# A change to a kernel

A Trainium2 kernel in Tile. Each change is traced through the code before it is run; then its result is given, and at the end why.

## The inputs

From the reference program:

~~~python
D_MODEL = 1024
BATCH = 1
SEQ = 256
DEPTH = 2
GRID_W = 64
Q_BLOCK = 128
HEAD_DIM = 64
ROPE_THETA = 10000.0
EPS = 1e-6
NEG_INF = -1e30
A_HEADS = 8
A_KV_HEADS = 2
B_HEADS = 8
B_BRANCHES = ((128, 1), (512, 4), (2048, 16))
NUM_BUCKETS = 32
REL_MAX_DISTANCE = 1024
C_HEADS = 16
C_Q_RANK = 256
C_KV_RANK = 128
C_NOPE_DIM = 64
C_ROPE_DIM = 32
C_V_DIM = 64
D_FF = 4 * D_MODEL
A_Q_W = A_HEADS * HEAD_DIM
A_KV_W = A_KV_HEADS * HEAD_DIM
B_W = B_HEADS * HEAD_DIM
AB_IN_W = A_Q_W + 2 * A_KV_W + 3 * B_W
AB_OUT_IN = A_Q_W + B_W
C_DOWN_W = C_Q_RANK + C_KV_RANK + C_ROPE_DIM
C_QK_DIM = C_NOPE_DIM + C_ROPE_DIM
C_OUT_IN = C_HEADS * C_V_DIM
N_EVEN = (DEPTH + 1) // 2
N_ODD = DEPTH // 2
kernel_name = "hybrid_gqa_dilated_mla_encoder"
_drawn_inputs = setup_inputs
def setup_inputs(seed: int = 0) -> dict:
    key = jax.random.key(seed)
    ks = jax.random.split(key, 20)
    f32 = jnp.float32
    def w(k, shape, fan_in):
        return jax.random.normal(k, shape, f32) * (fan_in ** -0.5)
    def g(k, shape):
        return 1.0 + 0.02 * jax.random.normal(k, shape, f32)
    return {
        "x": jax.random.normal(ks[0], (BATCH, SEQ, D_MODEL), f32),
        "norm_mix_g": g(ks[1], (DEPTH, D_MODEL)),
        "norm_mlp_g": g(ks[2], (DEPTH, D_MODEL)),
        "ab_w_in": w(ks[3], (N_EVEN, D_MODEL, AB_IN_W), D_MODEL),
        "a_q_norm_g": g(ks[4], (N_EVEN, HEAD_DIM)),
        "a_k_norm_g": g(ks[5], (N_EVEN, HEAD_DIM)),
        "ab_w_out": w(ks[6], (N_EVEN, AB_OUT_IN, D_MODEL), AB_OUT_IN),
        "rel_bias": 0.2 * jax.random.normal(ks[7], (NUM_BUCKETS, B_HEADS), f32),
        "c_w_down": w(ks[8], (N_ODD, D_MODEL, C_DOWN_W), D_MODEL),
        "c_q_norm_g": g(ks[9], (N_ODD, C_Q_RANK)),
        "c_kv_norm_g": g(ks[10], (N_ODD, C_KV_RANK)),
        "c_w_uq": w(ks[11], (N_ODD, C_Q_RANK, C_HEADS * C_QK_DIM), C_Q_RANK),
        "c_w_ukv": w(ks[12], (N_ODD, C_KV_RANK, C_HEADS * (C_NOPE_DIM + C_V_DIM)), C_KV_RANK),
        "c_w_out": w(ks[13], (N_ODD, C_OUT_IN, D_MODEL), C_OUT_IN),
        "mlp_w1": w(ks[14], (DEPTH, D_MODEL, D_FF), D_MODEL),
        "mlp_w2": w(ks[15], (DEPTH, D_FF, D_MODEL), D_FF),
        "final_norm_g": g(ks[16], (D_MODEL,)),
    }
def setup_inputs(seed=0):
    import zlib
    import numpy as np
    out = dict(_drawn_inputs(seed))
    spreads = {}
    factors = {'norm_mix_g': 7.994,
     'a_q_norm_g': 8.0,
     'a_k_norm_g': 8.0,
     'c_q_norm_g': 8.0,
     'c_kv_norm_g': 8.0,
     'final_norm_g': 2.841}
    for name, (base, spread) in spreads.items():
        noise = np.random.default_rng([zlib.crc32(name.encode()), seed]).standard_normal(out[name].shape)
        drawn = base * np.exp(spread * noise) if base else spread * noise
        out[name] = __import__('jax').numpy.asarray(drawn.astype(out[name].dtype))
    for name, factor in factors.items():
        out[name] = (out[name] * factor).astype(out[name].dtype)
    return out
~~~

## The kernel

This version passes the check below. Parts that the changes do not touch are left out, as marked.

~~~python
import math
from contextlib import ExitStack
from itertools import chain
import numpy as np
import concourse.bass as bass
import concourse.tile as tile
from concourse import mybir
from concourse._compat import with_exitstack
F32 = mybir.dt.float32
F32R = mybir.dt.float32r
BF16 = mybir.dt.bfloat16
AF = mybir.ActivationFunctionType
OP = mybir.AluOpType
AX = mybir.AxisListType
PSUM = bass.MemoryType.PSUM
DRAM = bass.MemoryType.DRAM
P = 128
D = 1024
S = 256
NT = S // P
KT = D // P
GRID_W = 64
EPS = 1e-6
NEG = -1e30
HA = 8
HB = 8
HC = 16
DFF = 4096
CW = 2048
BRANCHES = ((128, 1), (512, 4), (2048, 16))
# ... lines 31 to 37 stand in the diff
N_K = 1024
def shape_constants():
    f = np.float32
    def inv_freq(dim):
        return np.power(f(10000.0), -np.arange(0, dim, 2, dtype=f) / f(dim), dtype=f)
    row = np.repeat(np.arange(S // GRID_W, dtype=f), GRID_W)
    col = np.tile(np.arange(GRID_W, dtype=f), S // GRID_W)
    ang = np.concatenate([row[:, None] * inv_freq(32)[None], col[:, None] * inv_freq(32)[None]], 1)
    cosa, sina = np.cos(ang, dtype=f), np.sin(ang, dtype=f)
    cosa = np.concatenate([cosa, cosa], 1)
    sina = np.concatenate([-sina, sina], 1)
    angc = np.arange(S, dtype=f)[:, None] * inv_freq(32)[None]
    cosc, sinc = np.cos(angc, dtype=f), np.sin(angc, dtype=f)
    cosc = np.concatenate([cosc, cosc], 1).T
    sinc = np.concatenate([-sinc, sinc], 1).T
    c = np.zeros((P, N_K), f)
    for t in range(NT):
        rows = slice(t * P, (t + 1) * P)
        c[:, K_COSA + 64 * t:K_COSA + 64 * t + 64] = cosa[rows]
        c[:, K_SINA + 64 * t:K_SINA + 64 * t + 64] = sina[rows]
# ... lines 58 to 60 left out
    c[:, K_KR:K_KR + S] = np.concatenate([sinc, sinc, cosc, cosc], 0)
    c[:, K_ID:K_ID + P] = np.eye(P, dtype=f)
    c[:, K_FLIP:K_FLIP + P] = np.eye(P, dtype=f)[::-1]
    d = np.arange(-(S - 1), S)
    nb = NUM_BUCKETS // 2
    exact = nb // 2
    n = np.abs(d)
    nf = np.maximum(n, 1).astype(f)
    large = exact + (np.log(nf / f(exact)) / f(math.log(REL_MAX_DISTANCE / exact))
                     * f(nb - exact)).astype(np.int32)
    bucket = np.where(d > 0, nb, 0) + np.where(n < exact, n, np.minimum(large, nb - 1))
# ... lines 72 to 74 left out
    oh = np.zeros((NUM_BUCKETS + 1, 2 * S), f)
    oh[bucket, np.arange(len(d))] = 1.0
# ... lines 77 to 93 left out
RAW_BUFS, W_BUFS, LEAD = 3, 8, 4
N_SPIN = 9
SHARE_AB = (0, 2, 1, 0, 0, 1, 2, 2)
SHARE_C = (1, 1, 2, 1, 1, 2) + (1,) * 10
SIDE_STEPS = (1, 1, 2, 1, 1, 1, 1, 1, 1)
ORDER = weight_chunks()
N_CH = len(ORDER)
def pack_weights(ab_w_in, ab_w_out, c_w_down, c_w_uq, c_w_ukv, c_w_out, mlp_w1, mlp_w2):
# ... lines 102 to 107 left out
    kva, qb, kb, vb = win[:, 512:768], win[:, 768:1280], win[:, 1280:1792], win[:, 1792:2304]
    wout = np.concatenate([wout[:512][perm], wout[512:]], 0)
    kr = c_w_down[0][:, 384:]
    krs = np.concatenate([kr[:, 16:], kr[:, :16]], 1)
    down = np.concatenate([c_w_down[0][:, :384], krs, krs, kr, kr], 1)
    uq = c_w_uq[0].reshape(256, HC, 96)
    uq = np.concatenate([uq, uq[:, :, 80:96], uq[:, :, 64:80]], 2).reshape(256, HC * 128)
    ukv = c_w_ukv[0].reshape(128, HC, 2, 64).transpose(0, 2, 1, 3).reshape(128, 2048)
    out = np.zeros((N_CH, P, CW), np.float32)
    for i, (name, j) in enumerate(ORDER):
        if name == "qA":
            a = kmajor(qa[512 * j:512 * j + 512])
        elif name == "kvA":
            a = kmajor(kva)
        elif name == "qkB":
            half, which = divmod(j, 2)
            a = kmajor((qb, kb)[which][:, 256 * half:256 * half + 256])
        elif name == "vB":
# ... lines 126 to 134 left out
        elif name == "ukv":
            a = ukv
        elif name.startswith("w1"):
            a = kmajor(mlp_w1[int(name[3])][:, 256 * j:256 * j + 256])
        else:
            a = kmajor(mlp_w2[int(name[3])][256 * j:256 * j + 256])
# ... lines 141 to 147 stand in the diff
    ap = ctx.enter_context(tc.tile_pool(name="ap", bufs=1))
    sp = ctx.enter_context(tc.tile_pool(name="sp", bufs=4))
    ps = ctx.enter_context(tc.tile_pool(name="ps", bufs=1, space=PSUM))
    dp = ctx.enter_context(tc.tile_pool(name="dp", bufs=1, space=DRAM))
    def psum(tag, bufs):
        return ps.tile([P, 512], F32, name=tag, tag=tag, bufs=bufs)
    def mm_bank():
        return psum("mm", 4)
    def s_bank():
        return psum("s", 2)
    def t_bank():
        return psum("o", 2)
    def o_bank():
        return psum("o", 2)
    def small(n, bufs=4):
        return sp.tile([P, n], F32, name=f"sm{n}", tag=f"sm{n}", bufs=bufs)
    def work():
        return sp.tile([P, 512], F32, name="work", tag="work", bufs=5)
    def halves(z):
        return z.rearrange("p (m t) -> p m t", m=2)
    raws, parts, done = {}, {}, set()
    at = {"take": 0, "piece": 0, "quarter": 0}
    def load(i, pieces=1):
        if i >= N_CH:
            return
        raws[i] = wp.tile([P, CW], F32, name="raw", tag="raw", bufs=RAW_BUFS)
        for q in range(pieces):
            s = slice(q * CW // pieces, (q + 1) * CW // pieces)
            nc.sync.dma_start(raws[i][:, s], wall[i, :, s])
    def split_piece():
        i, q = divmod(at["piece"], 4)
        n = 2 if i >= 5 else 1
        at["piece"] += n
        if q % 2 == 0:
            parts[i, q // 2] = [wp.tile([P, CW // 2], F32R, name=z, tag=z, bufs=W_BUFS) for z in ("whi", "wlo")]
# ... lines 183 to 192 stand in the diff
            if p >= 4 * N_CH or p >= at["quarter"] + LEAD:
                return
            if p % 4 == 0 and p // 4 >= 4 and p // 4 - 4 not in done:
                return
            split_piece()
    def quarter(n=2):
        at["quarter"] += 1
        pump(n)
    def take(name, j, n, whole=True):
        i = at["take"]
        assert ORDER[i] == (name, j), (ORDER[i], name, j)
        at["take"] += 1
        while whole and at["piece"] < 4 * i + 4:
            split_piece()
        def operand(k, c=slice(None)):
            half, kk = divmod(k, n // 2)
            return tuple(z.rearrange("p (k c) -> p k c", k=n // 2)[:, kk, c] for z in parts[i, half])
        return i, operand
    ALL = slice(None)
    def cols(i, n=P):
        return slice(i * n, i * n + n)
    def mm3(out, a, b, first, last):
        (ah, al), (bh, bl) = a, b
        nc.tensor.matmul(out, ah, bh, start=first, stop=False)
        nc.tensor.matmul(out, ah, bl, start=False, stop=False)
        return nc.tensor.matmul(out, al, bh, start=False, stop=last)
    def pair(z, *idx):
        return z[0][idx], z[1][idx]
# ... lines 221 to 259 stand in the diff
        else:
            m = mhalf[:, :n]
        nc.gpsimd.tensor_tensor(y, u, m, op=OP.pow)
        nc.gpsimd.tensor_tensor(z, y, y, op=OP.mult)
# ... lines 264 to 277 stand in the diff
            dg = sp.tile([P, P], F32, name="dg", tag="dg", bufs=4)
            nc.vector.tensor_scalar(dg, ident, columns(t), None, op0=OP.mult)
            nc.tensor.matmul(bank[:, which * S + t * P:which * S + t * P + P], ones, dg, start=True, stop=True)
    def attention(heads, fill, dst):
        n = len(heads)
        sb, prob, sums, pts = {}, {}, {}, {}
        def scores(h):
            if h < n:
                sb[h] = s_bank()
                heads[h]["scores"](sb[h])
        def maxima(h):
            if h < n:
                prob[h] = sp.tile([P, NT, S], F32, name="prob", tag="prob", bufs=3)
                sums[h] = small(2)
                heads[h]["max"](h, sb[h], prob[h])
        def exps(h):
            if h < n:
                heads[h]["exp"](h, sb.pop(h), prob[h], sums[h])
        def norm(h):
            if h < n:
                r = small(2)
                nc.vector.reciprocal(r, sums[h])
                for i in range(NT):
                    nc.vector.tensor_scalar(prob[h][:, i], prob[h][:, i], r[:, i:i + 1], None, op0=OP.mult)
# ... lines 302 to 319 left out
        for h in range(n):
            flipped = heads[h]["flip"]
            pt = t_bank()
# ... lines 323 to 327 left out
            pts[h] = sp.tile([P, 512], F32, name="pts", tag="pts", bufs=3)
# ... lines 329 to 345 left out
    def scaled_softmax(scale, nscale):
# ... lines 347 to 351 left out
        def ex(h, sb, p, l):
            for i in range(NT):
                nc.scalar.activation(p[:, i], sb[:, cols(i, S)], AF.Exp, bias=nb[h][:, i:i + 1],
                                     scale=scale[:, i:i + 1], accum_out=l[:, i:i + 1])
        return {"max": mx, "exp": ex, "flip": False}
    def residual(acc, t, c, scale=None):
# ... lines 358 to 363 left out
    def turn(c, t, gbase):
        with tc.high_priority():
            pt = t_bank()
# ... lines 367 to 370 left out
            gv, pv = (z.rearrange("p (k t) -> p k t", k=4) for z in (gt, pt))
            nc.vector.tensor_tensor(gv, pv, g[:, gbase + 4 * c:gbase + 4 * c + 4][:, :, None].to_broadcast([P, 4, P]),
                                    op=OP.mult)
            hi, lo = hT[0][:, ks, cols(t)], hT[1][:, ks, cols(t)]
# ... lines 375 to 414 left out
    def mlp(l, final, store):
        h2, down_w = {}, {}
        acc = {}
        with tc.tile_pool(name=f"mlp{l}", bufs=3) as mp:
# ... lines 419 to 422 left out
            def activate(u, m, bank):
                if m == 0:
                    h2[u] = [mp.tile([P, 2, S], F32R, name=z, tag=z) for z in ("h2h", "h2l")]
                hi, lo = (z[:, m] for z in h2[u])
# ... lines 427 to 496 left out
            for t in range(NT):
                y = mp.tile([P, D], F32, name="y", tag="y", bufs=2)
                sq = small(4)
                def add(acc_part, lo, hi, t=t):
                    dst = xh[:, t, lo:hi]
                    nc.vector.scalar_tensor_tensor(dst, acc_part, rs2[:, t:t + 1], dst, op0=OP.mult, op1=OP.add)
# ... lines 503 to 513 left out
                u0, u1, a, r = (small(1) for _ in range(4))
                for q in range(2):
                    last = s_bank()
                    i, w = down_w[15]
                    lo = 512 + S * q
                    for k in range(2):
                        mm3(last[:, :S], tok(h2[15], k, t), w(k, slice(lo, lo + S)), k == 0, k == 1)
                    add(last[:, :S], lo, lo + S)
                    square(1 + q, lo, lo + S)
                    if q == 0:
                        nc.vector.tensor_tensor(u0, sq[:, 0:1], sq[:, 1:2], op=OP.add)
                        nc.vector.tensor_scalar(u0, u0, 1.0 / D, EPS, op0=OP.mult, op1=OP.add)
                mean = nc.vector.tensor_scalar(u1, sq[:, 2:3], 1.0 / D, u0, op0=OP.mult, op1=OP.add)
                nc.gpsimd.tensor_tensor(r, u1, mhalf[:, :1], op=OP.pow)
                with tc.issue_after(mean.ins):
                    gain(nc.vector, 512, D)
                nc.scalar.activation(y[:, :512], y[:, :512], AF.Copy, scale=r)
                nc.vector.scalar_tensor_tensor(a, r, u1, r, op0=OP.mult, op1=OP.mult)
                nc.vector.tensor_scalar(a, a, -0.5, 1.5, op0=OP.mult, op1=OP.add)
                nc.scalar.activation(y[:, :512], y[:, :512], AF.Copy, scale=a)
                nc.vector.tensor_scalar(y[:, 512:], y[:, 512:], r, a, op0=OP.mult, op1=OP.mult)
                nc.scalar.dma_start(store[cols(t), :512], y[:, :512])
                nc.sync.dma_start(store[cols(t), 512:], y[:, 512:])
    with tc.tile_pool(name="l0", bufs=1) as lp:
        qA = [lp.tile([P, 4, S], F32R, name=f"qA{s}") for s in range(2)]
        kdA = lp.tile([P, 2, S], F32R, name="kdA")
        klA = lp.tile([P, 2, S], F32R, name="klA")
        vA = lp.tile([P, NT, P], F32, name="vA")
        qB = [lp.tile([P, 4, S], F32R, name=f"qB{s}") for s in range(2)]
        kdB = lp.tile([P, HB, S], F32R, name="kdB")
        klB = lp.tile([P, HB, S], F32R, name="klB")
        vB = lp.tile([P, NT, 512], F32, name="vB")
        early = ap.tile([P, 5 * P], F32, name="early", tag="OT1")
        tab = early[:, :4 * P].rearrange("p (a t e) -> p a t e", a=4, t=NT)
        gaq = early[:, 4 * P:]
# ... lines 549 to 555 stand in the diff
        oh = sp.tile([P, 512], F32, name="oh", tag="prob", bufs=3)
        nc.vector.memset(rb, 1.0)
        for s in range(2):
            other = slice(64 - 64 * s, 128 - 64 * s)
            nc.gpsimd.memset(klA[other, s].bitcast(F32), 0.0)
            nc.gpsimd.memset(klB[other, s::2].bitcast(F32), 0.0)
# ... lines 562 to 602 stand in the diff
            nc.sync.dma_start(bias[j], bass.AP(tensor=line_d.tensor, offset=line_d.offset + 4 * S * j,
                                               ap=[[1, P], [2 * S, 2], [1, 3 * P]]))
        def rope_a(a, src, heads, i, t):
            b = work()
            v = src.rearrange("p (h e) -> p h e", e=64)
            av, bv = (z[:, :64 * heads].rearrange("p (h e) -> p h e", e=64) for z in (a, b))
            cs, sn = tab[:, i, t], tab[:, i + 1, t]
            nc.vector.tensor_tensor(av, v, cs[:, None, :].to_broadcast([P, heads, 64]), op=OP.mult)
            nc.vector.tensor_tensor(bv[:, :, 0:32], v[:, :, 32:64],
                                    sn[:, None, 0:32].to_broadcast([P, heads, 32]), op=OP.mult)
            nc.vector.tensor_tensor(bv[:, :, 32:64], v[:, :, 0:32],
                                    sn[:, None, 32:64].to_broadcast([P, heads, 32]), op=OP.mult)
            nc.vector.tensor_tensor(a, a, b[:, :64 * heads], op=OP.add)
        def stack(dst, src, col):
            for s in range(2):
                own, other = cols(s, 64), cols(1 - s, 64)
# ... lines 619 to 675 stand in the diff
            for s in range(2):
                own, other = cols(s, 64), cols(1 - s, 64)
# ... lines 678 to 687 stand in the diff
                    for k in range(4 * z, 4 * z + 4):
                        mm3(pb[:, cols(t, S)], tok(hT, k, t), w(k), k == 0, k == 7)
                    if t + z == 2:
                        done.add(i)
# ... lines 692 to 698 stand in the diff
                        mm3(kb[:, cols(m, S)], w(k, cols(m)), pair(hT, ALL, k), k == 0, k == 7)
                    if m + z == 2:
                        done.add(i)
                    if m == 1 and z == 0:
                        for t in range(NT):
# ... lines 704 to 710 stand in the diff
                                        q[:, t * S + m * P:t * S + m * P + P], flip)
            two = slice(2 * half, 2 * half + 2)
            stack(qB, halves(pt), (two, ALL))
            kf = work()
            nc.vector.tensor_tensor(halves(kf), halves(kb), rs_b[:, None, :].to_broadcast([P, 2, S]), op=OP.mult)
            for s in range(2):
                own, other = cols(s, 64), cols(1 - s, 64)
                hs = slice(4 * half + s, 4 * half + s + 3, 2)
                nc.scalar.copy(kdB[own, hs], halves(kf[own]))
                nc.vector.tensor_tensor(klB[own, hs], halves(kf[own]), kdB[own, hs].bitcast(F32), op=OP.subtract)
                nc.scalar.copy(kdB[other, hs], halves(kf[own]))
            yield
        def v_b():
            va = [mm_bank() for _ in range(NT)]
            for j in range(2):
                i, w = take("vB", j, 4)
                for k in range(4):
                    for t in range(NT):
                        mm3(va[t], tok(hT, 4 * j + k, t), w(k), j + k == 0, j * 4 + k == 7)
                    if k == 3:
                        done.add(i)
# ... lines 732 to 738 stand in the diff
                for i in range(NT):
                    o = sb[:, cols(i, S)]
                    nc.tensor.matmul(o, q[s][:, j, cols(order[i])], kd, start=True, stop=False)
                    nc.tensor.matmul(o, q[s][:, j, cols(order[i])], kl, start=False, stop=True)
            return f
        def head_a(h):
            j, s = divmod(h, 2)
            return {"scores": scores_two(qA, kdA[:, s], klA[:, s], s, j, (0, 1)),
                    "v": lambda c: vA[:, c, cols(s, 64)],
                    **scaled_softmax(fq[:, 2 * j + s], nfq[:, 2 * j + s])}
        def head_b(h):
            j, s = divmod(h, 2)
            nb = {}
            def mx(n, sb, p):
                m, nb[0] = small(2), small(2)
                for i in range(NT):
                    nc.vector.tensor_tensor_reduce(
                        out=p[:, i], in0=sb[:, cols(i, S)], in1=bias[j][:, s, i * P:i * P + S],
                        op0=OP.add, op1=OP.max, scale=1.0, scalar=-3.0e38, accum_out=m[:, i:i + 1])
                nc.vector.tensor_scalar(nb[0], m, -1.0, None, op0=OP.mult)
                if s == 1 and j < 2:
                    load_bias(j + 2)
            def ex(n, sb, p, l):
                for i in range(NT):
                    nc.scalar.activation(p[:, i], p[:, i], AF.Exp, bias=nb[0][:, i:i + 1],
# ... lines 764 to 774 stand in the diff
        fl = filler()
        phase = [0]
        def fill(h, part):
            if phase[0] == 0:
                n = 1 if h < 7 else 100
            else:
                n = SHARE_AB[h - 8] if part == 0 and h < 16 else 0
            if h < 0:
                n = 1
            for _ in range(n):
                r = next(fl, None)
                if r == "second":
                    phase[0] = 1
# ... lines 788 to 802 stand in the diff
    out_second("outA", OT, oacc, G_MLP)
    mlp(0, False, None)
    with tc.tile_pool(name="l1", bufs=1) as lp:
        cqT = [lp.tile([P, 2, S], F32R, name=f"cqT{i}") for i in range(2)]
        ckT = [lp.tile([P, S], F32R, name=f"ckT{i}") for i in range(2)]
        qT = lp.tile([P, HC, S], F32, name="qT")
        kT = lp.tile([P, HC, S], F32, name="kT")
        vC = lp.tile([P, NT, D], F32, name="vC")
        kra = lp.tile([P, S], F32, name="kra")
        both = lp.tile([P, 2 * NT], F32, name="both")
        sc, nsc = both[:, :NT], both[:, NT:]
        OT = [ap.tile([P, KT, S], F32R, name=f"OT{i}", tag=f"OT{i}") for i in range(2)]
        M_CK, M_CQ0, M_CQ1, M_KR = 2, 0, 1, 3
        pd = {M_CK: s_bank(), M_CQ0: s_bank(), M_CQ1: mm_bank(), M_KR: mm_bank()}
        order = (M_CK, M_CQ0, M_CQ1, M_KR)
        sqs = sp.tile([P, 2, S], F32, name="sqs", tag="prob", bufs=3)
        ckg = sp.tile([P, 2, S], F32, name="ckg", tag="prob", bufs=3)
        def after_down(m):
            v = pd[m][:, :S]
            if m == M_KR:
                nc.scalar.copy(kra, v)
            elif m == M_CK:
                nc.scalar.activation(ckg[:, 0], v, AF.Copy, scale=g[:, G_CKV:G_CKV + 1])
                nc.scalar.activation(ckg[:, 1], v, AF.Square)
            else:
                gc = g[:, G_CQ + m:G_CQ + m + 1]
                nc.scalar.activation(cqT[0][:, m], v, AF.Copy, scale=gc)
                nc.vector.scalar_tensor_tensor(cqT[1][:, m], v, gc, cqT[0][:, m].bitcast(F32),
                                               op0=OP.mult, op1=OP.subtract)
                nc.scalar.activation(sqs[:, m], v, AF.Square)
        u1 = mean_square("c")
        for j in range(2):
            i, w = take("down", j, 4)
            for n, m in enumerate(order):
                for k in range(4):
                    kk = 4 * j + k
# ... lines 839 to 845 left out
        def latent():
# ... lines 847 to 852 left out
            uu, eu, f = small(6), small(2), small(6)
# ... lines 854 to 874 left out
        def q_up(j):
            i, w = take("uq", j, 2)
            for hp in range(4):
                pb = mm_bank()
# ... lines 879 to 888 left out
        side = latent()
# ... lines 890 to 897 left out
        def k_up(q):
            pb = mm_bank()
# ... lines 900 to 908 left out
        for c in range(2):
            for t in range(NT):
                pb = mm_bank()
# ... lines 912 to 914 left out
        oacc = {}
        def filler():
# ... lines 917 to 923 left out
            yield
            for _ in up:
                yield
            yield "second"
            yield from out_first("outC", OT, oacc)
        fl = filler()
        phase = [0]
        def fill(h, part):
            if h < 0 or part == 1 or h >= 16:
# ... lines 933 to 935 left out
            for _ in range(n):
                if next(fl, None) == "second":
                    phase[0] = 1
        def head_c(h):
            def scores(sb):
                for i in range(NT):
                    nc.tensor.matmul(sb[:, cols(i, S)], qT[:, h, cols(i)], kT[:, h], start=True, stop=True)
            return {"scores": scores, "v": lambda c: vC[:, c, cols(h, 64)], **soft}
        soft = scaled_softmax(sc, nsc)
        attention([head_c(h) for h in range(HC)], fill, OT)
        for _ in fl:
            pass
    out_second("outC", OT, oacc, G_MLP + KT)
    mlp(1, True, out)
def kernel(x, norm_mix_g, norm_mlp_g, ab_w_in, a_q_norm_g, a_k_norm_g, ab_w_out, rel_bias, c_w_down,
           c_q_norm_g, c_kv_norm_g, c_w_uq, c_w_ukv, c_w_out, mlp_w1, mlp_w2, final_norm_g):
    import concourse.bacc as bacc
    from concourse.bass_utils import run_bass_kernel_spmd
    a = {k: np.asarray(v) for k, v in locals().items() if k not in ("bacc", "run_bass_kernel_spmd")}
    const, onehot = shape_constants()
    def column(v):
# ... lines 957 to 968 stand in the diff
        "relb": np.ascontiguousarray(a["rel_bias"]),
    }
    nc = bacc.Bacc("TRN2", target_bir_lowering=False, num_devices=1)
    args = [nc.dram_tensor(f"in_{k}", v.shape, mybir.dt.from_np(v.dtype), kind="ExternalInput").ap()
            for k, v in arrays.items()]
    out = nc.dram_tensor("out_0", (S, D), F32, kind="ExternalOutput").ap()
    with tile.TileContext(nc) as tc:
        encoder(tc, *args, out)
    r = run_bass_kernel_spmd(nc, [{f"in_{k}": v for k, v in arrays.items()}], core_ids=[0])
    return r.results[0]["out_0"].reshape(1, S, D)
~~~

## The check

Each version is built for the chip and then run in the instruction-level simulator with its race detector on. The run must end, and the outputs must be finite and agree with the reference within bounds. A version can fail by a data race, a semaphore race, a deadlock, NaN or inf, wrong values, a read of memory that it has not written, or a refusal by the build. The simulator fills memory that was never written with NaN and refuses most reads of bytes that still belong to an earlier tile. Tile gives a tile its slot at its first write; tiles of one tag take their slots in the order in which the code first writes them, while other ready work may be reordered; a deadlock over slots is found when the kernel is built. The race detector takes semaphore waits and drains, with what follows from them, as order. Queue order serves between TensorE's matmuls and transposes, except in the row-tile case below; on another engine it does not order a compute instruction's write after an earlier compute instruction's read, whatever the distance. It also counts as data races, when nothing orders them, two engines on one PSUM bank and 32-partition quadrant, reads included; two matmuls from different row tiles of one tiling mode into one bank and quadrant; and two Pool instructions in which different Q7 cores both read or both write the same 16 partitions, the cores being counted from each operand's start partition. A wait on an engine's compute instruction covers its earlier compute instructions. Most reads of SBUF or PSUM bytes last written under another tensor's name are refused, padding included.

## Change 1, to the kernel above

~~~diff
--- before.py
+++ after.py
@@ -31,7 +31,7 @@
 NUM_BUCKETS = 32
 REL_MAX_DISTANCE = 1024
 G_MIX, G_MLP, G_CQ, G_CKV = 0, 16, 32, 34
-N_G = 35
+N_G = 36
 R_AQ, R_AK, R_FIN = 0, 64, 128
 N_R = 128 + D
 K_COSA, K_SINA, K_CS, K_KR, K_ID, K_FLIP = 0, 128, 256, 512, 768, 896
@@ -141,7 +141,7 @@
         out[i] = a
     return out
 @with_exitstack
-def encoder(ctx: ExitStack, tc: tile.TileContext, x, xt, wall, gcol, grow, const, onehot, relb, out):
+def encoder(ctx: ExitStack, tc: tile.TileContext, x, xg, wall, grow, const, onehot, relb, out):
     nc = tc.nc
     cp = ctx.enter_context(tc.tile_pool(name="cp", bufs=1))
     wp = ctx.enter_context(tc.tile_pool(name="wp", bufs=1))
@@ -183,10 +183,11 @@
         hi, lo = parts[i, q // 2]
         raw = raws[i][:, 512 * q:512 * (q + n)]
         s = slice(512 * (q % 2), 512 * (q % 2 + n))
-        nc.scalar.copy(hi[:, s], raw)
+        cast = nc.scalar.copy(hi[:, s], raw)
         nc.vector.tensor_tensor(lo[:, s], raw, hi[:, s].bitcast(F32), op=OP.subtract)
         if q + n == 4:
             load(i + RAW_BUFS)
+        return cast
     def pump(n=2):
         for _ in range(n):
             p = at["piece"]
@@ -221,39 +222,42 @@
     def tok(z, k, t):
         return pair(z, ALL, k, cols(t))
     g = cp.tile([P, N_G], F32, name="g")
-    xT = ap.tile([P, KT, S], F32, name="xT", tag="OT0")
-    xt_v = xt.rearrange("(k p) t -> p k t", p=P)
+    xgt = ap.tile([P, N_G + KT * S], F32, name="xgt", tag="OT0")
+    def xT(k):
+        return xgt[:, N_G + k * S:N_G + k * S + S]
     def load_x(eng, a, b):
-        eng.dma_start(xT[:, a:b], xt_v[:, a:b])
+        lo, hi = (N_G + k * S if k else 0 for k in (a, b))
+        eng.dma_start(xgt[:, lo:hi], xg[:, lo:hi])
+    def hold(dma, ins):
+        tc.add_manual_dep(dma.ins, ins.ins.name, mybir.DependencyInfo(
+            mybir.DependencyClass.Sync, mybir.DependencyReason.DATA), reason="hold")
     load_x(nc.scalar, 0, 1)
-    nc.scalar.dma_start(g, gcol)
     load_x(nc.scalar, 1, 2)
+    load_x(nc.scalar, 2, 4)
     warm = small(1)
     nc.vector.memset(warm, 0.0)
     nc.scalar.activation(warm, warm, AF.Exp)
     idle = work().bitcast(BF16)[:, :512]
     nc.vector.memset(idle, 0.0)
-    raws[0] = wp.tile([P, CW], F32, name="raw", tag="raw", bufs=RAW_BUFS)
-    for a, b in ((0, 1), (1, 2), (2, 4)):
-        for q in range(a, b):
-            nc.sync.dma_start(raws[0][:, cols(q, 512)], wall[0, :, cols(q, 512)])
-        if a > 0:
-            load_x(nc.sync, 2 * a, 2 * b)
-    load(1, 2)
-    load(2)
     kc = cp.tile([P, N_K], F32, name="kc")
     xh = cp.tile([P, NT, D], F32, name="xh")
-    nc.sync.dma_start(kc, const)
+    for i in range(2):
+        raws[i] = wp.tile([P, CW], F32, name="raw", tag="raw", bufs=RAW_BUFS)
+    for q in range(4):
+        nc.sync.dma_start(raws[0][:, cols(q, 512)], wall[0, :, cols(q, 512)])
+    for q in range(2):
+        load_x(nc.sync, 4 + 2 * q, 6 + 2 * q)
+        nc.sync.dma_start(raws[1][:, cols(q, 1024)], wall[1, :, cols(q, 1024)])
     ident, flip = kc[:, K_ID:K_ID + P], kc[:, K_FLIP:K_FLIP + P]
     junk = cp.tile([P, 512], BF16, name="junk")
-    mhalf = cp.tile([P, 16], F32, name="mhalf")
+    mhalf = cp.tile([P, 18], F32, name="mhalf")
     nc.gpsimd.memset(mhalf, -0.5)
     ones = cp.tile([P, P], F32, name="ones")
     nc.gpsimd.memset(ones, 1.0)
     hTs = ap.tile([P, KT, 2, S], F32R, name="hTs", tag="hTs")
     hT = [hTs[:, :, i] for i in range(2)]
     def rsqrt(u, n, dst):
-        y, z = (small(16)[:, :n] for _ in range(2))
+        y, z = (small(18)[:, :n] for _ in range(2))
         if len(u.shape) == 3:
             y, z, dst = (v.rearrange("p (t h) -> p t h", t=u.shape[1]) for v in (y, z, dst))
             m = mhalf[:, :n].rearrange("p (t h) -> p t h", t=u.shape[1])
@@ -264,14 +268,17 @@
         nc.gpsimd.tensor_tensor(z, z, u, op=OP.mult)
         nc.gpsimd.tensor_scalar(z, z, -0.5, 1.5, op0=OP.mult, op1=OP.add)
         nc.gpsimd.tensor_tensor(dst, y, z, op=OP.mult)
+    def squares(part, t, c):
+        nc.scalar.activation(junk, xh[:, t, cols(c, 512)], AF.Square, accum_out=part[:, 2 * c + t:2 * c + t + 1])
+    def mean_of(part, u):
+        nc.gpsimd.tensor_tensor(u, part[:, 0:2], part[:, 2:4], op=OP.add)
+        nc.gpsimd.tensor_scalar(u, u, 1.0 / D, EPS, op0=OP.mult, op1=OP.add)
     def mean_square(name):
         part, u = small(4), cp.tile([P, NT], F32, name=f"u{name}")
         for t in range(NT):
             for c in range(2):
-                nc.scalar.activation(junk, xh[:, t, cols(c, 512)], AF.Square,
-                                     accum_out=part[:, 2 * c + t:2 * c + t + 1])
-        nc.gpsimd.tensor_tensor(u, part[:, 0:2], part[:, 2:4], op=OP.add)
-        nc.gpsimd.tensor_scalar(u, u, 1.0 / D, EPS, op0=OP.mult, op1=OP.add)
+                squares(part, t, c)
+        mean_of(part, u)
         return u
     def row_scales(bank, which, columns):
         for t in range(NT):
@@ -549,7 +556,6 @@
         rs_b = lp.tile([P, S], F32, name="rs_b")
         fq = lp.tile([P, HA, NT], F32, name="fq")
         nfq = lp.tile([P, HA, NT], F32, name="nfq")
-        rs0 = lp.tile([P, NT], F32, name="rs0")
         rq0 = lp.tile([P, NT], F32, name="rq0")
         rb = lp.tile([NUM_BUCKETS + 1, HB], F32, name="rb")
         OT = [ap.tile([P, KT, S], F32R, name=f"OT{i}", tag=f"OT{i}") for i in range(2)]
@@ -562,41 +568,6 @@
         nc.gpsimd.dma_start(gaq, bass.AP(tensor=grow.tensor, offset=grow.offset, ap=[[0, P], [1, P]]))
         nc.gpsimd.dma_start(oh[:NUM_BUCKETS + 1, :], onehot)
         nc.gpsimd.dma_start(rb[:NUM_BUCKETS, :], relb)
-        acc = [mm_bank() for _ in range(NT)]
-        with tc.manual_schedule():
-            spin = s_bank()
-            for _ in range(N_SPIN):
-                nc.tensor.matmul(spin, idle[:, :P], idle, start=True, stop=True)
-            for j in range(2):
-                i, w = take("qA", j, 4, whole=False)
-                for k in range(4):
-                    kk = 4 * j + k
-                    gc = g[:, G_MIX + kk:G_MIX + kk + 1]
-                    split_piece()
-                    nc.scalar.activation(hT[0][:, kk], xT[:, kk], AF.Copy, scale=gc)
-                    nc.vector.scalar_tensor_tensor(hT[1][:, kk], xT[:, kk], gc, hT[0][:, kk].bitcast(F32),
-                                                   op0=OP.mult, op1=OP.subtract)
-                    for t in range(NT):
-                        mm3(acc[t], tok(hT, kk, t), w(k), kk == 0, kk == 7)
-                    at["quarter"] += 1
-                done.add(i)
-                if j == 0:
-                    nc.sync.dma_start(xh, x.rearrange("(t p) d -> p t d", p=P))
-            lines = o_bank()
-            nc.tensor.matmul(lines[:HB, :], rb, oh[:NUM_BUCKETS + 1, :], start=True, stop=True)
-            line_d = dp.tile([HB, 2 * S], F32, name="line_d")
-            ls = sp.tile([P, 512], F32, name="ls", tag="pts", bufs=3)
-            nc.scalar.copy(ls[:HB, :], lines[:HB, :])
-            nc.gpsimd.dma_start(line_d, ls[:HB, :])
-        i, w = take("kvA", 0, 8)
-        acckv = [mm_bank() for _ in range(NT)]
-        for q in range(4):
-            for k in (2 * q, 2 * q + 1):
-                for t in range(NT):
-                    mm3(acckv[t][:, :S], tok(hT, k, t), w(k), k == 0, k == 7)
-            if q == 3:
-                done.add(i)
-            quarter()
         bias = {}
         def load_bias(j):
             bias[j] = lp.tile([P, 2, 3 * P], F32, name="bias", tag="bias", bufs=2)
@@ -619,57 +590,61 @@
                 nc.scalar.copy(dst[s][own, col[0], col[1]], src[own])
                 nc.vector.tensor_tensor(dst[s][other, col[0], col[1]], src[own],
                                         dst[s][own, col[0], col[1]].bitcast(F32), op=OP.subtract)
-        def mixer_a():
-            sums = sp.tile([P, NT, 10], F32, name="sums", tag="sums", bufs=1)
-            for t in range(NT):
-                sq, sk = work(), work()
-                nc.scalar.activation(sq, acc[t], AF.Square)
-                nc.scalar.activation(sk[:, :P], acckv[t][:, :P], AF.Square)
-                nc.vector.reduce_sum(sums[:, t, 0:8], sq.rearrange("p (h e) -> p h e", e=64), axis=AX.X)
-                nc.vector.reduce_sum(sums[:, t, 8:10], sk[:, :P].rearrange("p (h e) -> p h e", e=64), axis=AX.X)
-                yield
-            for r, (gi, t) in enumerate((a, b) for a in range(2) for b in range(NT)):
-                cs, sn = kc[:, K_COSA + 64 * t:K_COSA + 64 * t + 64], kc[:, K_SINA + 64 * t:K_SINA + 64 * t + 64]
-                gv = gaq[:, cols(gi, 64)]
-                nc.gpsimd.tensor_tensor(tab[:, 2 * gi, t], cs, gv, op=OP.mult)
-                nc.gpsimd.tensor_tensor(tab[:, 2 * gi + 1, t, 0:32], sn[:, 0:32], gv[:, 32:64], op=OP.mult)
-                nc.gpsimd.tensor_tensor(tab[:, 2 * gi + 1, t, 32:64], sn[:, 32:64], gv[:, 0:32], op=OP.mult)
-            u0 = mean_square("a")
-            eu = small(2)
-            nc.gpsimd.tensor_scalar(eu, u0, EPS, None, op0=OP.mult)
-            rsqrt(u0, NT, rs0)
-            nc.gpsimd.tensor_scalar(rq0, rs0, 0.125, None, op0=OP.mult)
-            rk, f = small(4), sp.tile([P, NT, 8], F32, name="fa", tag="fa", bufs=1)
+        sums = sp.tile([P, NT, 10], F32, name="sums", tag="sums", bufs=1)
+        st = sp.tile([P, NT, 9], F32, name="st", tag="st", bufs=1)
+        fa = lp.tile([P, NT, 9], F32, name="fa")
+        kr = sp.tile([P, NT, P], F32, name="kr", tag="pts", bufs=3)
+        part, rk = small(4), small(4)
+        ua = cp.tile([P, NT], F32, name="ua")
+        eu = small(2)
+        qr = {}
+        def rs0(t):
+            return fa[:, t, 8:9]
+        def tables():
+            for gi in range(2):
+                for t in range(NT):
+                    cs, sn = kc[:, K_COSA + 64 * t:K_COSA + 64 * t + 64], kc[:, K_SINA + 64 * t:K_SINA + 64 * t + 64]
+                    gv = gaq[:, cols(gi, 64)]
+                    nc.gpsimd.tensor_tensor(tab[:, 2 * gi, t], cs, gv, op=OP.mult)
+                    nc.gpsimd.tensor_tensor(tab[:, 2 * gi + 1, t, 0:32], sn[:, 0:32], gv[:, 32:64], op=OP.mult)
+                    nc.gpsimd.tensor_tensor(tab[:, 2 * gi + 1, t, 32:64], sn[:, 32:64], gv[:, 0:32], op=OP.mult)
+        def sums_q(t):
+            sq = work()
+            nc.scalar.activation(sq, acc[t], AF.Square)
+            nc.vector.reduce_sum(sums[:, t, 0:8], sq.rearrange("p (h e) -> p h e", e=64), axis=AX.X)
+        def sums_k():
+            sk = work()
+            for t in range(NT):
+                nc.scalar.activation(sk[:, cols(t)], acckv[t][:, :P], AF.Square)
+            for t in range(NT):
+                nc.vector.reduce_sum(sums[:, t, 8:10], sk[:, cols(t)].rearrange("p (h e) -> p h e", e=64), axis=AX.X)
+        def norms():
+            mean_of(part, ua)
+            nc.gpsimd.tensor_scalar(eu, ua, EPS, None, op0=OP.mult)
             for t in range(NT):
                 nc.gpsimd.tensor_scalar(sums[:, t], sums[:, t], 1.0 / 64, eu[:, t:t + 1], op0=OP.mult, op1=OP.add)
             rsqrt(sums[:, :, 8:10], 4, rk)
-            keys.append(rk)
-            yield
-            for t in range(NT):
-                rsqrt(sums[:, t, 0:8], 8, f[:, t])
-            nc.gpsimd.tensor_scalar(fq, f.rearrange("p t h -> p h t"), 0.125, None, op0=OP.mult)
-            nc.gpsimd.tensor_scalar(nfq, f.rearrange("p t h -> p h t"), -0.125, None, op0=OP.mult)
-            yield
-            for t in range(NT):
-                qr = sp.tile([P, 512], F32, name="qr", tag="prob", bufs=3)
-                rope_a(qr, acc[t], HA, 0, t)
-                pt = t_bank()
-                for j in range(4):
-                    nc.tensor.transpose(pt[:, cols(j)], qr[:, cols(j)], ident)
-                stack(qA, pt.rearrange("p (j q) -> p j q", j=4), (ALL, cols(t)))
-                yield
-            rsp = o_bank()
-            row_scales(rsp, 0, lambda t: rs0[:, t:t + 1])
-            nc.scalar.copy(rs_b, rsp[:, :S])
-            yield
-        def mixer_a_keys(rk):
-            kr = sp.tile([P, NT, P], F32, name="kr", tag="pts", bufs=3)
-            for t in range(NT):
-                rope_a(kr[:, t], acckv[t][:, :P], 2, 2, t)
+            nc.gpsimd.tensor_copy(st[:, :, 0:8], sums[:, :, 0:8])
+            nc.gpsimd.tensor_copy(st[:, :, 8], ua)
+            rsqrt(st, 18, fa.rearrange("p t h -> p (t h)"))
+            nc.gpsimd.tensor_scalar(rq0, fa[:, :, 8], 0.125, None, op0=OP.mult)
+            f = fa.rearrange("p t h -> p h t")[:, 0:8]
+            nc.gpsimd.tensor_scalar(fq, f, 0.125, None, op0=OP.mult)
+            nc.gpsimd.tensor_scalar(nfq, f, -0.125, None, op0=OP.mult)
+        def rope_q(t):
+            qr[t] = sp.tile([P, 512], F32, name="qr", tag="prob", bufs=3)
+            rope_a(qr[t], acc[t], HA, 0, t)
+        def turn_q(t):
+            pt = t_bank()
+            for j in range(4):
+                nc.tensor.transpose(pt[:, cols(j)], qr[t][:, cols(j)], ident)
+            stack(qA, pt.rearrange("p (j q) -> p j q", j=4), (ALL, cols(t)))
+        def scale_k():
+            for t in range(NT):
                 for gq in range(2):
                     nc.vector.tensor_scalar(kr[:, t, cols(gq, 64)], kr[:, t, cols(gq, 64)],
                                             rk[:, 2 * t + gq:2 * t + gq + 1], None, op0=OP.mult)
-                nc.scalar.activation(vA[:, t], acckv[t][:, P:2 * P], AF.Copy, scale=rs0[:, t:t + 1])
+        def turn_k():
             pk = o_bank()
             for t in range(NT):
                 nc.tensor.transpose(pk[:, cols(t)], kr[:, t], ident)
@@ -678,10 +653,16 @@
                 nc.scalar.copy(kdA[own, s], pk[own, :S])
                 nc.vector.tensor_tensor(klA[own, s], pk[own, :S], kdA[own, s].bitcast(F32), op=OP.subtract)
                 nc.scalar.copy(kdA[other, s], pk[own, :S])
-            yield
-        def qk_b(half, bank):
+        def values_a():
+            for t in range(NT):
+                nc.scalar.activation(vA[:, t], acckv[t][:, P:2 * P], AF.Copy, scale=rs0(t))
+        def spread():
+            rsp = o_bank()
+            row_scales(rsp, 0, rs0)
+            nc.scalar.copy(rs_b, rsp[:, :S])
+        def qk_b(half):
             i, w = take("qkB", 2 * half, 8)
-            pb = bank()
+            pb = mm_bank()
             q = work()
             for t in range(NT):
                 for z in range(2):
@@ -692,7 +673,7 @@
                     quarter()
                     yield
             i, w = take("qkB", 2 * half + 1, 8)
-            kb = bank()
+            kb = mm_bank()
             for m in range(2):
                 for z in range(2):
                     for k in range(4 * z, 4 * z + 4):
@@ -704,7 +685,7 @@
                             nc.scalar.activation(q[:, cols(t, S)], pb[:, cols(t, S)], AF.Copy, scale=rq0[:, t:t + 1])
                     quarter()
                     yield
-            pt = bank()
+            pt = mm_bank()
             for m in range(2):
                 for t in range(NT):
                     nc.tensor.transpose(pt[:, m * S + t * P:m * S + t * P + P],
@@ -732,7 +713,7 @@
                     quarter()
                     yield
             for t in range(NT):
-                nc.scalar.activation(vB[:, t], va[t], AF.Copy, scale=rs0[:, t:t + 1])
+                nc.scalar.activation(vB[:, t], va[t], AF.Copy, scale=rs0(t))
             yield
         def scores_two(q, kd, kl, s, j, order):
             def f(sb):
@@ -764,11 +745,95 @@
                                          accum_out=l[:, i:i + 1])
             return {"scores": scores_two(qB, kdB[:, h], klB[:, h], s, j, (1, 0)), "max": mx, "exp": ex,
                     "v": lambda c: vB[:, c, cols(h, 64)], "flip": True}
-        oacc = {}
+        b0 = qk_b(0)
+        acc = [mm_bank() for _ in range(NT)]
+        acckv = [mm_bank() for _ in range(NT)]
+        with tc.manual_schedule():
+            spin = s_bank()
+            for _ in range(N_SPIN):
+                nc.tensor.matmul(spin, idle[:, :P], idle, start=True, stop=True)
+            nc.gpsimd.tensor_copy(g, xgt[:, :N_G])
+            tables()
+            for j in range(2):
+                i, w = take("qA", j, 4, whole=False)
+                for k in range(4):
+                    kk = 4 * j + k
+                    gc = xgt[:, G_MIX + kk:G_MIX + kk + 1]
+                    cast = split_piece()
+                    if kk == 2:
+                        raws[2] = wp.tile([P, CW], F32, name="raw", tag="raw", bufs=RAW_BUFS)
+                        hold(nc.sync.dma_start(raws[2], wall[2]), cast)
+                        nc.sync.dma_start(kc, const)
+                        nc.sync.dma_start(xh, x.rearrange("(t p) d -> p t d", p=P))
+                    nc.scalar.activation(hT[0][:, kk], xT(kk), AF.Copy, scale=gc)
+                    nc.vector.scalar_tensor_tensor(hT[1][:, kk], xT(kk), gc, hT[0][:, kk].bitcast(F32),
+                                                   op0=OP.mult, op1=OP.subtract)
+                    for t in range(NT):
+                        mm3(acc[t], tok(hT, kk, t), w(k), kk == 0, kk == 7)
+                    at["quarter"] += 1
+                done.add(i)
+            i, w = take("kvA", 0, 8, whole=False)
+            def kv(q):
+                for k in (2 * q, 2 * q + 1):
+                    for t in range(NT):
+                        mm3(acckv[t][:, :S], tok(hT, k, t), w(k), k == 0, k == 7)
+                if q == 3:
+                    done.add(i)
+                at["quarter"] += 1
+            def split(n):
+                for _ in range(n):
+                    split_piece()
+            split(2)
+            sums_q(0)
+            split(1)
+            sums_q(1)
+            split(1)
+            kv(0)
+            lines = o_bank()
+            nc.tensor.matmul(lines[:HB, :], rb, oh[:NUM_BUCKETS + 1, :], start=True, stop=True)
+            rope_q(0)
+            split(1)
+            kv(1)
+            line_d = dp.tile([HB, 2 * S], F32, name="line_d")
+            ls = sp.tile([P, 512], F32, name="ls", tag="pts", bufs=3)
+            nc.scalar.copy(ls[:HB, :], lines[:HB, :])
+            nc.gpsimd.dma_start(line_d, ls[:HB, :])
+            squares(part, 0, 0)
+            squares(part, 0, 1)
+            split(1)
+            kv(2)
+            squares(part, 1, 0)
+            squares(part, 1, 1)
+            split(1)
+            rope_q(1)
+            kv(3)
+            sums_k()
+            norms()
+            split(1)
+            next(b0)
+            turn_q(0)
+            for t in range(NT):
+                rope_a(kr[:, t], acckv[t][:, :P], 2, 2, t)
+            next(b0)
+            turn_q(1)
+            next(b0)
+            scale_k()
+            for _ in range(4):
+                next(b0)
+            turn_k()
+            values_a()
+            next(b0)
+            spread()
         for j in range(2):
             load_bias(j)
+        oacc = {}
         def filler():
-            yield from qk_b(1, mm_bank)
+            b1 = qk_b(1)
+            for _ in range(2):
+                next(b1)
+                yield
+            yield from b0
+            yield from b1
             yield from v_b()
             yield "second"
             yield from out_first("outA", OT, oacc)
@@ -788,15 +853,6 @@
                     return
                 if r is None and n == 100:
                     return
-        keys = []
-        side = mixer_a()
-        for n, _ in enumerate(qk_b(0, s_bank)):
-            for _ in range(SIDE_STEPS[n]):
-                next(side, None)
-        for _ in side:
-            pass
-        for _ in mixer_a_keys(keys[0]):
-            pass
         attention([head_a(h) for h in range(HA)] + [head_b(h) for h in range(HB)], fill, OT)
         for _ in fl:
             pass
@@ -957,12 +1013,11 @@
         return v.reshape(-1, P).T
     arrays = {
         "x": np.ascontiguousarray(a["x"][0]),
-        "xt": np.ascontiguousarray(a["x"][0].T),
+        "xg": np.ascontiguousarray(np.concatenate(
+            [column(a["norm_mix_g"]), column(a["norm_mlp_g"]), column(a["c_q_norm_g"]), column(a["c_kv_norm_g"]),
+             np.zeros((P, 1), np.float32), a["x"][0].T.reshape(KT, P, S).transpose(1, 0, 2).reshape(P, -1)], 1)),
         "wall": pack_weights(a["ab_w_in"], a["ab_w_out"], a["c_w_down"], a["c_w_uq"], a["c_w_ukv"],
                              a["c_w_out"], a["mlp_w1"], a["mlp_w2"]),
-        "gcol": np.ascontiguousarray(np.concatenate(
-            [column(a["norm_mix_g"]), column(a["norm_mlp_g"]), column(a["c_q_norm_g"]),
-             column(a["c_kv_norm_g"])], 1)),
         "grow": np.concatenate([a["a_q_norm_g"][0], a["a_k_norm_g"][0], a["final_norm_g"]])[None],
         "const": const,
         "onehot": onehot,
~~~

### Trace

1. Hunks in order.
   - `N_G` goes from 35 to 36.
   - The signature takes `xg` in place of `xt`, and `gcol` is gone.
   - `split_piece` returns its ScalarE cast.
   - `xgt` `[P, 2084]` takes tag `OT0`. `load_x` gets a new body, and `xT(k)` and `hold` are new.
   - The loads of `raws[0..1]` are reordered. The early `load(2)` and the DMA into `kc` are removed at this place.
   - `mhalf` and the `rsqrt` scratch are widened to 18.
   - `squares` and `mean_of` are factored out of `mean_square`.
   - Tile `rs0` is dropped, and the old manual block is removed.
   - `mixer_a` is broken into small functions, with new tiles `st`, `fa`, `ua`, `part` and `kr`.
   - `qk_b` always uses tag `mm`.
   - A long `manual_schedule` block holds spin, `g` copy, `tables()`, qA, kvA, ropes and eight `next(b0)`.
   - `filler` finishes `b0`.
   - The host packs `xg`.

2. Host packing against the readers. The gain columns are 16 + 16 + 2 + 1 + 1 zero = 36, which equals `N_G`. `G_CKV = 34` is still the last real column. x adds 8 × 256 = 2048 columns, for 2084 in all, the width of `xgt`. `reshape(KT, P, S).transpose(1, 0, 2)` puts feature 128k + p at column k·256 + t, as `xT(k)` reads it. The dict order x, xg, wall, grow, const, onehot, relb matches the new signature.

3. Coverage of `xgt`. `load_x(0,1)` covers 0:292 because `if k else 0` starts at 0. Then come 292:548 and 548:1060 on the scalar queue, and 1060:1572 and 1572:2084 on sync. There is no gap. Tag `OT0` is reused by `OT[0]`, first written in attention, after `g` and `hT` have been made from `xgt`. This closes.

4. Raw slots. With `RAW_BUFS` 3, `raws[0]` and `raws[1]` are written first, and `raws[2]` at kk = 2. `split_piece` at kk = 3 has q + n = 4 and calls `load(3)`, which reuses the slot of `raws[0]` after its four pieces. At kk = 7 it calls `load(4)`. First writes run 0, 1, 2, 3, 4, so the order holds.

5. Does `hold` make a cycle? `hold(nc.sync.dma_start(raws[2], wall[2]), cast)` links the DMA to the cast of piece 2. That cast reads `raws[0]` columns 1024:1536, loaded earlier on the sync queue. If the edge makes the DMA wait for the cast, nothing circular appears. The helper `issue_after(mean.ins)` is described as an edge to the earlier instruction from the later one, and `add_manual_dep(dma.ins, ins.ins.name)` is written in that sense. No cycle is shown.

6. Who writes `kc`, and before which read? The old code ran `nc.sync.dma_start(kc, const)` straight after `kc = cp.tile(...)`. The diff deletes that line. The only write in the new text is inside the qA loop, under `if kk == 2:`, as `nc.sync.dma_start(kc, const)`. `ident` and `flip` are only views.

7. Readers of `kc`, in code order. The manual block runs `nc.gpsimd.tensor_copy(g, xgt[:, :N_G])`, then `tables()`, then `for j in range(2)`. `tables()` with gi = 0, t = 0 takes `cs = kc[:, 0:64]` and `sn = kc[:, 128:192]`, then issues `nc.gpsimd.tensor_tensor(tab[:, 0, 0], cs, gv, op=OP.mult)`. No statement before that writes `kc`. The loop reaches kk = 2 only after `tables()` has issued all 12 Pool instructions (2 × 2 × 3).

8. Could scheduling move the DMA ahead of those reads? Dependencies come from the access history in the order of the code. The reads come first, so the later DMA is a write after read and has to wait for them. A manual schedule also keeps the written order, but only within each engine, so not between the Pool reads and a DMA on sync. The generator and function definitions do not help: `tables` is an ordinary function with no `yield`, so it runs at the call. The other operand, `gaq`, does have its writer ahead of it, `nc.gpsimd.dma_start(gaq, ...)`. The suspicion on `kc` therefore stands: the Pool multiply reads bytes with no earlier writer, in a tile that has not even had its first write.

9. Consequence if the read were let through. `tab` would hold NaN products. `rope_a` would carry them into `qr` and `kr`, then `qA` and `kdA`, and so into the attention scores. The read itself comes before all of that.

10. Remaining places: PSUM. Tag `mm` has 4 slots, taken by `acc[0..1]` and `acckv[0..1]`. `pb` of `b0` is first written at the first `next(b0)`, after `rope_q(0)` and `rope_q(1)` have made the last reads of `acc`. `kb` is first written at the fifth `next` and takes the other `acc` slot. `acckv` is last read in `values_a()`, before `b1` starts. There is no slot cycle.

11. Statistics. `rq0` is written in `norms()`, before the first `next(b0)`, and is read at the seventh. `rs_b` is written in `spread()` after the eighth and is read in the ninth. `rsqrt(st, 18, ...)` views scratch, destination and `mhalf[:, :18]` as `[P, 2, 9]`. `st[:, :, 8]` and `ua` are both `[P, 2]`. `squares` fills `part` columns 0, 2, 1 and 3 before `mean_of`. `xh` is loaded at kk = 2, well ahead of the first `squares`. These close.

12. Tag `prob`: `oh`, `qr[0]` and `qr[1]` fit 3 slots. Tag `pts`: `ls` is written first, then `kr`, and both fit. The Pool operands here are SBUF only, which the Trainium skill requires since GpSimd cannot touch PSUM.

13. Weighing. The one fault found is certain on every schedule: `tables()` reads `kc` before the only DMA that fills it. It comes at the start of the manual block, ahead of anything NaN could reach. Forecast: the version is stopped at a read of memory never written. NaN downstream is the less likely label for the same fault.

Verdict before the run: it reads memory that it has not written, or goes out of bounds (chance of passing: 3 in 100).

### Result

The version read memory that it had not written, or went out of bounds.

~~~text
RuntimeError: Attempt to read data for sbuf tensor kc_82 (id: 10) accessed memory that's uninitialized
~~~

## Trying a fix

Step 7 found this fault. The message's `kc_82` is the tile `kc`, read uninitialized by `tables()` ahead of `nc.sync.dma_start(kc, const)` at `kk == 2`. The tables must follow that write and precede `rope_q(0)`; calling them after the qA loop does both and keeps the delayed load.

~~~diff
--- before.py
+++ after.py
@@ -754,5 +754,4 @@
                 nc.tensor.matmul(spin, idle[:, :P], idle, start=True, stop=True)
             nc.gpsimd.tensor_copy(g, xgt[:, :N_G])
-            tables()
             for j in range(2):
                 i, w = take("qA", j, 4, whole=False)
@@ -773,4 +772,5 @@
                     at["quarter"] += 1
                 done.add(i)
+            tables()
             i, w = take("kvA", 0, 8, whole=False)
             def kv(q):
~~~

The twelve Pool multiplies now have the DMAs into `kc` and `gaq` ahead of them, and `rope_q(0)` reads `tab` only afterwards. No tile or slot is added, and the qA loop has no Pool compute instruction that the move could delay into a cycle. The remaining risk is a fault that the early stop hid, in the `hold` edge, the split `b0` generator or the left-out lines; the printed slot orders close, so passing is likely. Chance of passing: 85 in 100.

The patched version passed the check.

The pass confirms that the DMA into `kc` had to be traced before `tables()`; it was not run on a chip. The patch cures the fault: the 12 multiplies now depend on that write through Tile's own dependencies, with no manual edge. The printed lines show no other reader of `kc` before its DMA. The run proves no other hunk alone.

## Why change 1 failed

Tile draws a read-after-write dependency only from a write already traced when the read is traced; a DMA written later can only be ordered behind the read. The rule comes from the message and from Tile's access-history dependencies. A chip would be harmed too (not run): leftover SBUF bytes would enter the rotary tables, which feed q and k of the A heads. In the first kernel the DMA preceded every reader.

The trace in hindsight. The trace's forecast was right. Steps 6 and 7 decided it and hold: they found the one writer of `kc` and the Pool reads issued before it. Step 1 is loose: it calls `kr`, `part`, `ua` and `fa` new, but `mixer_a_keys` already made `kr`, `mean_square` made `part` and, called with "a", `ua`, and `mixer_a` made the tile named `fa`; the change moves them and widens `fa`. Of the five only `st` is new. Recounted: 16 + 16 + 2 + 1 + 1 = 36 columns, 2084 in all; loads end at 292, 548, 1060, 1572 and 2084; there are eight `next(b0)`, `rq0` is read in the seventh and `kb` first written in the fifth.

Two steps lean on inference. Step 5 takes the direction of the manual edge from its wording, and step 8 adds "A manual schedule also keeps the written order", which it did not need. The patched version keeps `hold`, the slots and the statistics, so they cause no deadlock or fault in the simulator, but its pass proves neither the direction of the edge nor the order that a manual schedule keeps.

To carry over. When a change moves the write that fills a tile, by DMA or by an engine, to a later place in the code, list every reader through its views and helper functions, and check that each read is traced after the write's new place.
